# A change to a kernel

A Trainium2 kernel in Tile. Each change is traced through the code before it is run; then its result is given, and at the end why.

## The inputs

From the reference program:

~~~python
D_MODEL = 1024
BATCH = 1
SEQ = 512
DEPTH = 2
GRID_W = 64
CTX_LEN = 256
NORM_EPS = 1e-6
N_MOD = 6
POOL_WINDOWS = (2, 4, 8, 16)
POOL_GROUP = 64
POOL_WIDTH = POOL_GROUP * len(POOL_WINDOWS)
N_HEADS = 8
N_KV_HEADS = 2
HEAD_DIM = 64
Q_PER_KV = N_HEADS // N_KV_HEADS
ATTN_WIDTH = N_HEADS * HEAD_DIM
KV_WIDTH = N_KV_HEADS * HEAD_DIM
Q_BLOCK = 128
ROPE_THETA = 10000.0
HG_HEADS = 4
HG_DK = 64
HG_DV = 64
HG_WIDTH = HG_HEADS * HG_DK
HG_CHUNK = 16
D_FF = ((8 * D_MODEL + 3 * 256 - 1) // (3 * 256)) * 256
IN_SIZES = (POOL_WIDTH,
            ATTN_WIDTH, KV_WIDTH, KV_WIDTH,
            HG_WIDTH, HG_WIDTH,
            HG_WIDTH, HG_WIDTH,
            HG_WIDTH,
            D_MODEL, D_MODEL, D_MODEL)
IN_WIDTH = sum(IN_SIZES)
IN_SPLITS = tuple(int(s) for s in np.cumsum(IN_SIZES)[:-1])
kernel_name = "hybrid_pool_gqa_hgrn2_dit_trunk"
_drawn_inputs = setup_inputs
def setup_inputs(seed: int = 0) -> dict:
    key = jax.random.key(seed)
    ks = jax.random.split(key, 24)
    f32 = jnp.float32
    nrm = lambda k, shape, s: jax.random.normal(k, shape, f32) * s
    return {
        'x': nrm(ks[0], (BATCH, SEQ, D_MODEL), 1.0),
        'c': nrm(ks[1], (BATCH, D_MODEL), 1.0),
        'ctx': nrm(ks[2], (BATCH, CTX_LEN, D_MODEL), 1.0),
        'c_ctx': nrm(ks[3], (D_MODEL,), 1.0),
        'w_ada': nrm(ks[4], (DEPTH, D_MODEL, N_MOD * D_MODEL), 0.5 * D_MODEL ** -0.5),
        'b_ada': nrm(ks[5], (DEPTH, N_MOD * D_MODEL), 0.01),
        'norm1_w': 1.0 + nrm(ks[6], (DEPTH, D_MODEL), 0.02),
        'w_in': nrm(ks[7], (DEPTH, D_MODEL, IN_WIDTH), D_MODEL ** -0.5),
        'pool_w': nrm(ks[8], (DEPTH, len(POOL_WINDOWS), POOL_GROUP, POOL_GROUP), POOL_GROUP ** -0.5),
        'pool_scale': 1.0 + nrm(ks[9], (DEPTH, POOL_WIDTH), 0.1),
        'q_norm_w': 1.0 + nrm(ks[10], (DEPTH, HEAD_DIM), 0.02),
        'k_norm_w': 1.0 + nrm(ks[11], (DEPTH, HEAD_DIM), 0.02),
        'hg_lb_logits': nrm(ks[12], (DEPTH, 2, HG_WIDTH), 0.5),
        'hg_norm_w': 1.0 + nrm(ks[13], (DEPTH, HG_DV), 0.02),
        'w_branch_pool': nrm(ks[14], (DEPTH, POOL_WIDTH, D_MODEL), POOL_WIDTH ** -0.5),
        'w_branch_attn': nrm(ks[15], (DEPTH, ATTN_WIDTH, D_MODEL), ATTN_WIDTH ** -0.5),
        'w_branch_hg': nrm(ks[16], (DEPTH, HG_WIDTH, D_MODEL), HG_WIDTH ** -0.5),
        'w_out': nrm(ks[17], (DEPTH, D_MODEL, D_MODEL), D_MODEL ** -0.5),
        'norm2_w': 1.0 + nrm(ks[18], (DEPTH, D_MODEL), 0.02),
        'w_ffn_in': nrm(ks[19], (DEPTH, D_MODEL, 2 * D_FF), D_MODEL ** -0.5),
        'w_ffn_out': nrm(ks[20], (DEPTH, D_FF, D_MODEL), D_FF ** -0.5),
    }
def setup_inputs(seed=0):
    import zlib
    import numpy as np
    out = dict(_drawn_inputs(seed))
    spreads = {}
    factors = {'ctx': 5.298,
     'b_ada': 3.652,
     'norm1_w': 6.532,
     'pool_scale': 2.673,
     'q_norm_w': 8.0,
     'k_norm_w': 8.0,
     'hg_norm_w': 8.0,
     'norm2_w': 6.79}
    for name, (base, spread) in spreads.items():
        noise = np.random.default_rng([zlib.crc32(name.encode()), seed]).standard_normal(out[name].shape)
        drawn = base * np.exp(spread * noise) if base else spread * noise
        out[name] = jnp.asarray(drawn.astype(out[name].dtype))
    for name, factor in factors.items():
        out[name] = (out[name] * factor).astype(out[name].dtype)
    return out
~~~

## The kernel

This version passes the check below. Parts that the changes do not touch are left out, as marked.

~~~python
from contextlib import ExitStack
import concourse.bass as bass
import concourse.tile as tile
from concourse import mybir
from concourse._compat import with_exitstack
F32 = mybir.dt.float32
F32R = mybir.dt.float32r
I32 = mybir.dt.int32
U8 = mybir.dt.uint8
AF = mybir.ActivationFunctionType
ALU = mybir.AluOpType
AX = mybir.AxisListType
PSUM = bass.MemoryType.PSUM
P = 128
SEQ = 512
CTX = 256
TOK = SEQ + CTX
D = 1024
KD = D // P
DEPTH = 2
NH = 8
NKV = 2
HD = 64
D_FF = 2816
NF = D_FF // P
FPARTS = ((0, 8), (8, 7), (15, 7))
EPS = 1e-6
LAT = (0, SEQ)
CT = (SEQ, TOK)
N_CM = 34
# ... lines 31 to 40 stand in the diff
def K(k):
    return C.get(f"{k}@{LAYER[0]}", C[k])
POOL_WINDOWS = (2, 4, 8, 16)
def view(t, p0, n, off, dims):
    a = t[:]
    ps = a.ap[0][0]
# ... lines 47 to 52 left out
def trunk_kernel(ctx: ExitStack, tc: tile.TileContext, io):
    nc = tc.nc
    cst = ctx.enter_context(tc.tile_pool(name="cst", bufs=1))
    pg = ctx.enter_context(tc.tile_pool(name="pg", bufs=NG))
    pw = ctx.enter_context(tc.tile_pool(name="pw", bufs=1))
    pt = ctx.enter_context(tc.tile_pool(name="pt", bufs=1))
    ps = ctx.enter_context(tc.tile_pool(name="ps", bufs=1, space=PSUM))
    dr = ctx.enter_context(tc.tile_pool(name="dr", bufs=1, space=bass.MemoryType.DRAM))
    def gt(name, shape=(P, 2, TOK), dtype=F32):
        return pg.tile(list(shape), dtype, tag="G", name=name)
    def t2(name, n, dtype=F32):
        return pt.tile([P, n], dtype, tag="t2", name=name, bufs=K("t2"), padded_shape=[P, 512])
    def t3(name):
        return pt.tile([P, TOK], F32, tag="t3", name=name, bufs=K("t3"))
    def gate_tile(name, n=TOK):
        return pt.tile([P, n], F32, tag="gate", name=name, bufs=3, padded_shape=[P, TOK + 32])
    def pd(name):
        return ps.tile([P, 512], F32, tag="d", name=name, bufs=2)
    def pm(name):
        return ps.tile([P, 1024], F32, tag="m", name=name, bufs=2)
    def px(k, name):
# ... lines 74 to 82 stand in the diff
    cs = cst.tile([P, KD, 2], F32, name="cs")
# ... lines 84 to 99 stand in the diff
        mstage = pg.tile([P, 7, P], F32, tag="G", name="mstage", padded_shape=[P, 12, P])
        nc.gpsimd.dma_start(mstage, io["masks"])
        nc.vector.tensor_copy(masks, mstage)
        for name, shape in (
            ("rcos", [P, 4, HD]),
# ... lines 105 to 112 stand in the diff
        t = pt.tile([P, n], F32, tag="rs_t", name="rs_t", bufs=3)
        nc.vector.tensor_scalar(x, ss, scale, EPS, ALU.mult, ALU.add)
        nc.vector.tensor_scalar(y, x.bitcast(I32), 1, None, ALU.logical_shift_right)
        nc.vector.tensor_scalar(y, y, -1.0, float(0x5F3759DF), ALU.mult, ALU.add)
        yf = y.bitcast(F32)
        for _ in range(3):
            nc.vector.scalar_tensor_tensor(t, yf, -0.5, yf, ALU.mult, ALU.mult)
            nc.vector.tensor_tensor(t, t, x, ALU.mult)
            nc.vector.scalar_tensor_tensor(yf, t, 1.5, yf, ALU.add, ALU.mult)
        return yf
    def ada_chunk(l, c, nvec):
        rt = pt.tile([P, 32 * nvec], F32, tag="ada_r", name="ada_r", bufs=2, padded_shape=[P, 64])
        for g in range(4):
            acc = pt.tile([P, nvec * 256], F32, tag="acc", name="acc", bufs=1, padded_shape=[P, 512])
            acc = acc.rearrange("p (v c) -> p v c", v=nvec)
            for kh in range(4):
                w = pw.tile([P, 2, 256], F32, tag="wr", name="wa", bufs=NWR)
                nc.sync.dma_start(w, io["w_ada"][l, 4 * c + g][:, kh * 512 : (kh + 1) * 512])
                for k in range(2):
                    kk = 2 * kh + k
# ... lines 133 to 142 left out
            tp = t2("ada_t", nvec * 256)
# ... lines 144 to 170 left out
    def tick(us):
        if ada_jobs:
            ada_time[0] += us
            while ada_jobs and ada_time[0] >= K("ada"):
                ada_time[0] -= K("ada")
                if next(ada_jobs[0], True):
                    ada_jobs.pop(0)
    def ada_drain(n):
        while len(ada_jobs) > n:
            run(ada_jobs.pop(0))
    ada = [cst.tile([P, 2, 48], F32, tag=f"ada{l}", name=f"ada{l}") for l in range(DEPTH)]
    amul = [cst.tile([P, 2, 2, KD], F32, tag=f"amul{l}", name=f"amul{l}") for l in range(DEPTH)]
    def modmul(l, n, nvec):
        sc = 8 if n == 0 else 32
        nc.vector.scalar_tensor_tensor(
            amul[l][:, n, 0:nvec, :],
            ada[l][:, 0:nvec, sc : sc + 8],
            1.0,
            normw[:, l, n, :].unsqueeze(1).to_broadcast([P, nvec, KD]),
            ALU.add,
            ALU.mult,
# ... lines 192 to 198 stand in the diff
        nt = w // P
        acc = pt.tile([P, 256], F32, tag="nacc", name="nacc", bufs=3)
        for d in range(KD):
            if d >= KD - ntail:
                yield
            if d == 0:
                nc.scalar.activation(acc, xsl(x, d, a, b), AF.Square)
            else:
                sq = pt.tile([P, 256], F32, tag="tq", name="nsq", bufs=K("tq"))
                nc.scalar.activation(sq, xsl(x, d, a, b), AF.Square)
                nc.vector.tensor_tensor(acc, acc, sq, ALU.add)
        yield
        ss = pm("nrm_t")[:, 0:nt]
        for j in range(nt):
            nc.tensor.matmul(
                ss[:, j : j + 1], acc[:, j * P : (j + 1) * P], ones, start=True, stop=True
# ... lines 215 to 228 stand in the diff
                r[:, j : j + 1].to_broadcast([P, P]),
                ident,
                start=True,
                stop=True,
# ... lines 233 to 248 stand in the diff
            for d in range(KD):
                shift(h[d][:, 0, a:b], h[d][:, 1, a:b], ts[d], ada[l][:, v, sh + d : sh + d + 1])
    def shift(hi, lo, t, sh):
        nc.scalar.activation(hi, t, AF.Identity, bias=sh)
        nc.vector.scalar_tensor_tensor(lo, t, sh, hi.bitcast(F32), ALU.add, ALU.subtract)
    def split(hi, lo, src, eng=None):
        nc.scalar.copy(hi, src)
        (eng or nc.vector).tensor_tensor(lo, src, hi.bitcast(F32), ALU.subtract)
    nld = [0]
    def pool_lo():
        k = K("wlq" if wide[0] else "wlp")
        return k and nld[0] % k == 0
    def load_w(src, kc, ncol=P):
        pad = [P, 1024 // ncol, ncol]
        hp = pad[1] // 2
        hi = pw.tile([P, kc, ncol], F32R, tag="wh", name="wh", bufs=3, padded_shape=pad)
        lo = pw.tile([P, kc, ncol], F32R, tag="wl", name="wl", bufs=3, padded_shape=pad)
        for k in range(0, kc, hp):
            n = min(hp, kc - k)
            raw = pw.tile([P, n, ncol], F32, tag="wr", name="wr", bufs=NWR, padded_shape=[P, hp, ncol])
# ... lines 269 to 273 left out
    def dgroup(wts, acts, grp, evac, ticks=True):
        s, e = grp
        wide[1] += 1
        o = (po if wide[0] and wide[1] % 2 else pd)("dn")
        nk = len(wts)
        for i, (w, a) in enumerate(zip(wts, acts)):
            for j in range(3):
                nc.tensor.matmul(
                    o[:, : e - s],
                    w[1] if j == 2 else w[0],
                    (a[1] if j == 1 else a[0])[:, s:e],
                    start=(i == 0 and j == 0),
                    stop=(i == nk - 1 and j == 2),
                )
        evac(o[:, : e - s], s, e)
        if ticks:
            tick((e - s) * nk * 3 / 2400)
    def E(c):
        return nc.gpsimd if c == "p" else nc.vector
# ... lines 293 to 303 stand in the diff
                st[0] += c
    def chain(*gens):
        for g in gens:
            yield from g
    def dense_g(wts, acts, groups, evac):
        for g in groups:
            dgroup(wts, acts, g, evac)
# ... lines 311 to 317 stand in the diff
        def advance():
            for n in list(pend):
                if next(n, 0) == 0:
                    pend.remove(n)
        for n in norms:
            next(n)
        for g, n in zip(groups, norms):
            for wts, acts, ev in tail:
                dgroup(wts, acts, g, ev, False)
# ... lines 327 to 335 stand in the diff
                if g in jg:
                    dgroup(wts, acts, g, ev, False)
                    advance()
    def wk(hl, n):
        return [(hl[0][:, k], hl[1][:, k]) for k in range(n)]
    def ak(tiles):
        return [(t[:, 0], t[:, 1]) for t in tiles]
    lbs = cst.tile([P, 2, 4], F32, name="lbs")
    def lower_bounds():
        lbl = pt.tile([P, DEPTH, 4], F32, tag="tq", name="lb", bufs=K("tq"), padded_shape=[P, DEPTH, P])
        nc.gpsimd.dma_start(lbl, io["lb"])
        m = pt.tile([P, 4], F32, tag="lbm", name="lbm")
        e = pt.tile([P, 2, 4], F32, tag="lbe", name="lbe")
        s = pt.tile([P, 4], F32, tag="lbsum", name="lbsum")
        nc.vector.tensor_tensor(m, lbl[:, 0], lbl[:, 1], ALU.max)
        nc.vector.tensor_tensor(e, lbl, m.unsqueeze(1).to_broadcast([P, 2, 4]), ALU.subtract)
        nc.scalar.activation(e, e, AF.Exp)
        nc.vector.tensor_tensor(s, e[:, 0], e[:, 1], ALU.add)
# ... lines 354 to 384 stand in the diff
            tp[:, 0:16].rearrange("p (j v) -> p v j", v=2),
            b_ada[:, 0, sl].unsqueeze(1).to_broadcast([P, 2, 8]),
            ALU.add,
        )
        if c:
            modmul(0, 0, 2)
    def layer(l, x, carry):
        LAYER[0] = l
        last = l == DEPTH - 1
        qgroups = [LAT] if last else [CT, LAT]
        agroups = [CT, LAT]
        halves = [(0, 256), (256, SEQ)]
        thirds = [CT] + halves
        two = halves if last else thirds
        qtok = SEQ if last else TOK
        nqt = qtok // P
        h = [gt(f"h{l}_{d}", dtype=F32R) for d in range(KD)]
        ha = ak(h)
        qkn = cst.tile([P, 2, HD], F32, tag="qkn", name="qkn")
# ... lines 404 to 410 stand in the diff
            f2 = gt("f2")
            jobs = []
            for dirn in range(2):
                def ev(o, s, e, dirn=dirn):
                    lb = lbs[:, 0, 2 * dirn + j : 2 * dirn + j + 1]
                    ol = lbs[:, 1, 2 * dirn + j : 2 * dirn + j + 1]
                    f = f2[:, 1 - dirn, s:e]
                    k = k2[:, dirn, s:e]
                    nc.scalar.activation(f, o, AF.Sigmoid)
                    nc.scalar.activation(k, o, AF.Sigmoid, scale=-1.0)
# ... lines 421 to 432 stand in the diff
        def hg_proj_g(j, res):
            yield from chain(*(dense_g(*jb) for jb in hg_proj(j, res)))
        chunk_sets = [(0, 4)] if last else [(0, 4), (4, 2)]
        def hg_mix(j, qd, q2, k2, f2):
            at = gt("at", [P, 2, 6, P])
            for lev in range(8):
                m = 1 << (lev - 1) if lev else 0
                if lev:
                    km = t3("km")
                    nc.scalar.copy(
                        km[:, :qtok].rearrange("p (b q i) -> p b q i", q=2, i=m),
                        view(k2, 0, P, 0, [[2 * m, qtok // (2 * m)], [TOK + m, 2], [1, m]]),
                    )
                for c0, cn in chunk_sets:
                    o = pm("lv")
                    for c in range(c0, c0 + cn):
                        for hh in range(2):
                            r = slice(64 * hh, 64 * hh + 64)
                            tok = slice(c * P, (c + 1) * P)
# ... lines 452 to 461 left out
                    src = o.rearrange("p (h c t) -> p h c t", h=2, c=4)[:, :, :cn]
                    dst = at[:, :, c0 : c0 + cn]
                    if lev:
                        mk = masks[:, lev - 1].unsqueeze(1).unsqueeze(1).to_broadcast([P, 2, cn, P])
                        nc.vector.copy_predicated(dst, mk, src)
                    else:
                        nc.scalar.copy(dst, src)
                    yield 0.5
# ... lines 470 to 472 left out
                nq2 = qtok // (2 * m)
                oq = view(q2, 0, P, 0, [[2 * m, nq2], [TOK + m, 2], [1, m]])
                iq = view(f2, 0, P, m, [[2 * m, nq2], [TOK - m, 2], [0, m]])
                E(K("oq")).tensor_tensor(oq, oq, iq, ALU.mult)
                for a, pa in ((0, 1), (1, 0)):
                    ok = view(k2, 0, P, a * (TOK + m), [[2 * m, nb2], [1, m]])
                    ik = view(f2, 0, P, pa * TOK + pa * m, [[2 * m, nb2], [0, m]])
                    E(K(f"ok{a}")).tensor_tensor(ok, ok, ik, ALU.mult)
                pv = view(f2, 0, P, 0, [[TOK, 2], [2 * m, nb2]])
                pv1 = view(f2, 0, P, m, [[TOK, 2], [2 * m, nb2]])
                E(K("f2")).tensor_tensor(pv, pv, pv1, ALU.mult)
# ... lines 484 to 492 stand in the diff
                    for c in range(c0, c0 + cn):
                        oo = (a * 4 + c - c0) * P
                        nc.tensor.transpose(o[:, oo : oo + P], k2[:, a, c * P : (c + 1) * P], ident)
# ... lines 496 to 501 stand in the diff
                        oo = (a * 4 + c - c0) * P
                        nc.tensor.matmul(
                            u[:, oo : oo + P],
                            kt[:, a, c],
                            hv[:, c, j * P : (j + 1) * P],
# ... lines 507 to 509 left out
                        us[a, c] = (u, oo)
                yield 1.5
                for a, order in ((0, (4, 5, 0, 1, 2, 3)), (1, (5, 4, 3, 2, 1, 0))):
                    for i in range(5):
                        c, cnext = order[i], order[i + 1]
                        if not c0 <= c < c0 + cn:
                            continue
                        u_, oo = us[a, c]
                        for hh in range(2):
                            r = slice(64 * hh, 64 * hh + 64)
                            src = u_[r, oo + 64 * hh : oo + 64 * hh + 64]
                            dst = st[r, a, cnext, r]
# ... lines 522 to 528 left out
            for c0, cn in chunk_sets:
                w = cn * P
                o = po("hgo")
                for c in range(c0, c0 + cn):
                    oo = slice((c - c0) * P, (c - c0 + 1) * P)
                    first = True
                    for a in range(2):
                        if (a, c) in ((0, 4), (1, 5)):
                            continue
                        nc.tensor.matmul(
                            o[:, oo],
                            st[:, a, c],
                            q2[:, 1 - a, c * P : (c + 1) * P],
                            start=first,
                            stop=False,
                        )
                        first = False
                    for hh in range(2):
                        nc.tensor.matmul(
                            o[64 * hh : 64 * hh + 64, oo],
                            hv[:, c, j * P + 64 * hh : j * P + 64 * hh + 64],
                            at[:, hh, c],
                            start=False,
# ... lines 552 to 589 stand in the diff
                sg = t2("sg", 512)
                nc.scalar.activation(sg[:, : e - s], o, AF.Silu)
                dst = hg32[0][:, j, s:e]
                nc.vector.tensor_tensor(dst, dst, sg[:, : e - s], ALU.mult)
            yield from dense_g(wk(cm(6 + j), KD), ha, qgroups, ev)
        def tm_weights(i):
            out = []
            for kp in range(2):
                hl = load_w(io["w_tm"][l, i, kp], 4, 256)
                out += [(hl[0][:, k], hl[1][:, k]) for k in range(4)]
            return out
        def tm(wts, t):
            o = pd("tm")
            for k in range(KD):
                for jj in range(3):
                    lhs = h[k][:, 1 if jj == 1 else 0, t * P : (t + 1) * P]
                    nc.tensor.matmul(
                        o[:, :256],
                        lhs,
                        wts[k][1 if jj == 2 else 0],
# ... lines 610 to 613 left out
        def qk_norm(o, nh, t, which):
            w = nh * HD
            n = f"qk{which}"
            sq = pt.tile([P, w], F32, tag="tq", name="qsq", bufs=K("tq"), padded_shape=[P, 256])
            nc.scalar.activation(sq, o, AF.Square)
            ss = pt.tile([P, nh], F32, tag=n + "ss", name="qss", bufs=2)
# ... lines 620 to 642 left out
        def tm_hv():
            wts = tm_weights(0)
            for t in (4, 5, 0, 1, 2, 3):
                o = tm(wts, t)
                nc.scalar.copy(hv[:, t], o[:, 0:256])
                yield 4.4
        def tm_kv():
            wts = tm_weights(1)
            for t in (4, 5, 0, 1, 2, 3):
                o = tm(wts, t)
                vv = o[:, 128:256].rearrange("p (g k) -> p g k", g=NKV)
                nc.scalar.copy(vhl[:, t, :, 0:HD], vv)
                nc.vector.tensor_tensor(
                    vhl[:, t, :, HD:P], vv, vhl[:, t, :, 0:HD].bitcast(F32), ALU.subtract
                )
                kv = qk_norm(o[:, 0:128], NKV, t, 1)
                kh = pt.tile([P, NKV, 2, 2, HD], F32R, tag="kh", name="kh", bufs=K("kh"))
                bc = kv.unsqueeze(2).to_broadcast([P, NKV, 2, HD])
                nc.scalar.copy(kh[:, :, 0], bc)
                nc.vector.tensor_tensor(kh[:, :, 1], bc, kh[:, :, 0].bitcast(F32), ALU.subtract)
                tp = px(K("trt"), "ktr")
                for g in range(NKV):
                    for a in range(2):
                        oo = (2 * g + a) * P
                        nc.tensor.transpose(
                            tp[:, oo : oo + P],
                            kh[:, g, a].rearrange("p d k -> p (d k)").bitcast(F32),
                            ident,
                        )
                for g in range(NKV):
                    nc.scalar.copy(
                        kab[g][:, :, t * P : (t + 1) * P],
                        tp[:, g * 256 : g * 256 + 256].rearrange("p (a t) -> p a t", a=2),
                    )
                yield 4.9
        def tm_q(hq):
            qt.extend([gt(f"qt{2 * hq + i}", [P, 2, TOK], F32R) for i in range(2)])
            wts = tm_weights(2 + hq)
            for t in range(nqt):
                o = tm(wts, t)
                q = qk_norm(o[:, :256], NH // 2, t, 0)
                qh = pt.tile([P, NH // 2, 2, HD], F32R, tag="kh", name="qh", bufs=K("kh"))
                split(qh[:, :, 0], qh[:, :, 1], q)
                tp = px(K("trt"), "qtr")
                for hd in range(NH // 2):
                    nc.tensor.transpose(
                        tp[:, hd * P : (hd + 1) * P],
                        qh[:, hd].rearrange("p d k -> p (d k)").bitcast(F32),
                        ident,
                    )
                for i in range(2):
                    nc.scalar.copy(
                        qt[2 * hq + i][:, :, t * P : (t + 1) * P],
                        tp[:, i * 256 : (i + 1) * 256].rearrange("p (a t) -> p a t", a=2),
                    )
                yield 4.9
# ... lines 699 to 708 left out
        def attn_pair(i):
# ... lines 710 to 712 left out
            for hh in range(2):
# ... lines 714 to 717 left out
                for t0, nt, k0, nk in units:
                    nkeys = nk * P
                    pts = [gt("ptp", [P, 2, 3, 256], F32R) for _ in range((nk + 2) // 3)]
                    for t in range(t0, t0 + nt):
# ... lines 722 to 743 left out
                        se = K("scale")[ntile[0] % len(K("scale"))]
# ... lines 745 to 749 left out
                        for b, k1 in enumerate(range(0, nk, 3)):
                            kn = min(3, nk - k1)
                            nptr[0] += 1
                            tp = px(K("ptt")[nptr[0] % len(K("ptt"))], "ptr")
# ... lines 754 to 777 left out
                    dst = a32[r, t0 * P : t0 * P + w]
# ... lines 779 to 781 left out
        def pool_tile(n_):
            return pg.tile([P, TOK + 32], F32, tag="G", name=n_, padded_shape=[P, 2 * TOK])
        segs = [(LAT, 0)] if last else [(LAT, 0), (CT, SEQ + 16)]
        pus = []
        def pool_proj(j):
            u = gate_tile("pu", TOK + 32)
            for (s, e), off in segs:
                nc.gpsimd.memset(u[:, off : off + 8], 0.0)
                nc.gpsimd.memset(u[:, off + 8 + e - s : off + 16 + e - s], 0.0)
            offs = dict((s, off) for (s, _), off in segs)
            pus.append(u)
            yield from dense_g(
                wk(cm(8 + j), KD), ha, qgroups,
                lambda o, s, e: nc.scalar.copy(u[:, offs[s] + 8 : offs[s] + 8 + e - s], o),
            )
        def pool_branch():
# ... lines 798 to 800 left out
            for j in range(2):
# ... lines 802 to 807 left out
                def sh(dst, src, a, b, rows, margin):
                    E(K("pb")).tensor_tensor(
                        dst[rows, margin : n - margin],
                        src[rows, margin + a : n - margin + a],
                        src[rows, margin + b : n - margin + b],
                        ALU.add,
                    )
                sh(sa, u, -1, 0, lo, 1)
                if j == 0:
                    E(K("pb")).tensor_copy(sb[0:64, 8 : n - 8], sa[0:64, 8 : n - 8])
# ... lines 818 to 821 left out
                    E(K("pb")).tensor_copy(sb[0:64, 8 : n - 8], sa[0:64, 8 : n - 8])
                    sh(sb, sa, -4, 4, hi, 8)
                for (s, e), off in segs:
                    ii = slice(off + 8, off + 8 + e - s)
                    E(K("pb")).tensor_scalar(
                        sb[:, off + 16 : off + e - s],
                        sb[:, off + 16 : off + e - s],
                        prc[:, j, 0:1],
                        None,
                        ALU.mult,
                    )
                    for p_, c_ in ((off + 8, 1), (off + e - s, 9)):
                        E(K("pb")).tensor_tensor(
                            sb[:, p_ : p_ + 8], sb[:, p_ : p_ + 8], prc[:, j, c_ : c_ + 8], ALU.mult
                        )
                    E(K("pb")).tensor_tensor(sb[:, ii], sb[:, ii], u[:, ii], ALU.subtract)
# ... lines 838 to 841 left out
                    nc.scalar.activation(
                        sa[:, ii], o[:, : e - s], AF.Copy, scale=pscale[:, l, j : j + 1]
                    )
                    split(out[:, 0, s:e], out[:, 1, s:e], sa[:, ii], E(K("sp")))
                outs.append(out)
            return outs
        def gate(d, b, raw, out, tag="gate"):
            if tag == "t3":
                sg = t3("gate")
            else:
                sg = gate_tile("gate")
            out.append(sg)
            f = AF.Identity if raw else AF.Sigmoid
            yield from dense_g(
                wk(cm(10 + 3 * d + b), KD), ha, qgroups,
                lambda o, s, e: nc.scalar.activation(sg[:, s:e], o, f),
# ... lines 858 to 880 stand in the diff
                nc.gpsimd.dma_start(xs[:, 2 * i : 2 * i + 2, :], x[i][:, :, :SEQ])
# ... lines 882 to 898 stand in the diff
            split(hgo[j][:, 0, :qtok], hgo[j][:, 1, :qtok], hg32[0][:, j, :qtok], E(K("sp")))
        attn_split((2, 3))
        pouts = pool_branch()
        bacts = [ak(pouts), ak(ao), ak(hgo)]
        y = []
        y32 = []
        def y_split(d, s, e):
            if d == len(y):
                y.append(gt(f"y{d}", dtype=F32R))
            split(y[d][:, 0, s:e], y[d][:, 1, s:e], y32[d // 2][:, d % 2, s:e])
        for d in range(KD):
            gates = early
            if d == 1 and not last:
                ada_jobs.extend(
# ... lines 913 to 921 left out
            for b, (k0, kn) in ((2, (6, 2)), (1, (2, 4)), (0, (0, 2))):
# ... lines 923 to 925 left out
                def ev(o, s, e, sg=sg):
# ... lines 927 to 938 left out
                E(K("ysum")[0]).tensor_tensor(yd, gates[0][:, s:e], gates[1][:, s:e], ALU.add)
                E(K("ysum")[1]).tensor_tensor(yd, yd, gates[2][:, s:e], ALU.add)
# ... lines 941 to 951 left out
        def resid(x, d, gcol):
            def ev(o, s, e):
# ... lines 954 to 966 left out
        first = [(ld(), acts, ev) for ld, acts, ev in wo[:3]]
# ... lines 968 to 974 left out
        h2 = [gt(f"h2{l}_{d}", dtype=F32R) for d in range(KD)]
        h2a = ak(h2)
        def ffn_jobs(f0, fn, g):
            jobs = []
# ... lines 979 to 992 left out
        for f0, fn in FPARTS:
            g = []
            if f0 == 0:
                jobs = []
# ... lines 997 to 1000 left out
                jobs = jobs[3:]
            else:
                jobs = ffn_jobs(f0, fn, g)
# ... lines 1004 to 1006 left out
            def ldo(d):
                src = io["w_f2"][l, f0 * KD * P * P + d * fn * P * P :][: fn * P * P]
                return wk(load_w(src.rearrange("(p c) -> p c", p=P), fn), fn)
            def evo(d):
                r = resid(x, d, 40)
                def ev(o, s, e):
# ... lines 1013 to 1017 left out
            if f0 + fn == NF and not last:
                carry = out_jobs[5:]
# ... lines 1020 to 1027 left out
    x, carry = xt, []
    for l in range(DEPTH):
        x, carry = layer(l, x, carry)
def _consts():
# ... lines 1032 to 1052 left out
    c["rsin"] = np.ascontiguousarray(sin.reshape(4, P, HD).transpose(1, 0, 2))
    rc = np.zeros((P, 2, 17), f)
    for gi, w in enumerate(POOL_WINDOWS):
# ... lines 1056 to 1058 left out
        rc[64 * (gi % 2) : 64 * (gi % 2) + 64, gi // 2] = np.concatenate([[f(1) / f(w)], r[:8], r[-8:]])[None]
    c["prc"] = rc
    return c
def _layout(inp):
    import numpy as np
    def ct(w, kt):
        l, k, n = w.shape
        return w.reshape(l, kt, P, n // P, P).transpose(0, 3, 2, 1, 4).reshape(l, n // P, P, kt * P)
    a = {}
    xx = np.concatenate([inp["x"][0], inp["ctx"][0]], 0)
    a["xT"] = xx.T.reshape(KD, P, TOK).transpose(1, 0, 2)
    a["cvec"] = np.stack([inp["c"][0], inp["c_ctx"]], -1).reshape(KD, P, 2).transpose(1, 0, 2)
    a["b_ada"] = inp["b_ada"].reshape(DEPTH, 48, P).transpose(2, 0, 1)
    a["normw"] = np.stack([inp["norm1_w"], inp["norm2_w"]], 1).reshape(DEPTH, 2, KD, P).transpose(3, 0, 1, 2)
# ... lines 1073 to 1078 stand in the diff
    for j in range(2):
        order += [zf + j, zb + j, hq + j]
    order += [hg, hg + 1, po, po + 1]
    for d in range(KD):
        order += [gp + d, gp + 8 + d, gp + 16 + d]
    a["w_cm"] = wi[:, order]
    w = inp["w_in"]
    tm = np.stack([w[:, :, c : c + 256] for c in (1280, 768, 256, 512)], 1)
    a["w_tm"] = tm.reshape(DEPTH, 4, 2, 4, P, 256).transpose(0, 1, 2, 4, 3, 5).reshape(DEPTH, 4, 2, P, 1024)
    a["w_br"] = ct(np.concatenate([inp["w_branch_pool"], inp["w_branch_attn"], inp["w_branch_hg"]], 1), KD)
    a["w_o"] = ct(inp["w_out"], KD)
    f1 = ct(inp["w_ffn_in"], KD)
    a["w_f1"] = f1[:, [i + NF * b for i in range(NF) for b in range(2)]]
    w2 = inp["w_ffn_out"]
    a["w_f2"] = np.concatenate(
        [ct(w2[:, f0 * P : (f0 + fn) * P], fn).reshape(DEPTH, -1) for f0, fn in FPARTS], 1
    )
    pw = np.zeros((DEPTH, 2, P, P), np.float32)
    for gi in range(4):
        r = slice(64 * (gi % 2), 64 * (gi % 2) + 64)
# ... lines 1099 to 1106 left out
def kernel(**inputs):
# ... lines 1108 to 1112 left out
    io = {
        k: nc.dram_tensor(k + "_dram", v.shape, mybir.dt.from_np(v.dtype), kind="ExternalInput").ap()
        for k, v in arrays.items()
    }
    io["out"] = nc.dram_tensor("out_dram", (P, KD, SEQ), F32, kind="ExternalOutput").ap()
# ... lines 1118 to 1122 left out
~~~

## The check

Each version is built for the chip and then run in the instruction-level simulator with its race detector on. The run must end, and the outputs must be finite and agree with the reference within bounds. A version can fail by a data race, a semaphore race, a deadlock, NaN or inf, wrong values, a read of memory that it has not written, or a refusal by the build. The simulator fills memory that was never written with NaN and refuses most reads of bytes that still belong to an earlier tile. Tile gives a tile its slot at its first write; tiles of one tag take their slots in the order in which the code first writes them, while other ready work may be reordered; a deadlock over slots is found when the kernel is built. The race detector takes semaphore waits and drains, with what follows from them, as order. Queue order serves between TensorE's matmuls and transposes, except in the row-tile case below; on another engine it does not order a compute instruction's write after an earlier compute instruction's read, whatever the distance. It also counts as data races, when nothing orders them, two engines on one PSUM bank and 32-partition quadrant, reads included; two matmuls from different row tiles of one tiling mode into one bank and quadrant; and two Pool instructions in which different Q7 cores both read or both write the same 16 partitions, the cores being counted from each operand's start partition. A wait on an engine's compute instruction covers its earlier compute instructions. Most reads of SBUF or PSUM bytes last written under another tensor's name are refused, padding included.

## Change 1, to the kernel above

~~~diff
--- before.py
+++ after.py
@@ -31,10 +31,11 @@
 NG = 21
 NWR = 4
 C = dict(
+    tail=0, hgc="v",
     scale="vap", wlp=2, rope="vvvvv", oq="p", ok0="p", ok1="v", f2="v",
     w1=92.0, w2=40.0, w3=34.0, w4=18.0, m1=15.0, m2=15.0, a3=70.0, a4=70.0,
     order1="vk1", order2="q0", order3="q1", t3=4, tq=3, t2=2, nm=6, kh=2,
-    trt="t", ptt="t", pvt="t", pb="v", sp="v", ysum="vv", ada=4.4, hgt="t", lvb=2, wlq=0, kmv="a", eg=3, ndn=0,
+    trt="t", ptt="t", pvt="t", pb="v", sp="v", ysum="vv", ada=4.4, hgt="t", lvb=2, wlq=0, kmv="a", eg=3, o1="vkj", ORD=("q0", "Q1", "pP", "ttt"), f1=1.0, f2s=1.0, f3=1.0, f4=1.0, h1=0, h2=0, h3=0, h4=0,
 )
 C.update({"ysum": "pv", "w3@1": 28, "w2@1": 50, "pb@0": "p", "w4@1": 24, "ok1@1": "p"})
 LAYER = [0]
@@ -74,9 +75,9 @@
         return {"t": po, "d": pd, "m": pm}[k](name)
     def po(name):
         return ps.tile([P, 512], F32, tag="t", name=name, bufs=2)
-    def const(name, shape, dtype=F32):
+    def const(name, shape, dtype=F32, eng=None):
         t = cst.tile(list(shape), dtype, tag=name, name=name)
-        nc.gpsimd.dma_start(t, io[name])
+        (eng or nc.gpsimd).dma_start(t, io[name])
         return t
     cvec = cst.tile([P, KD, 2], F32, tag="cvec", name="cvec")
     nc.sync.dma_start(cvec, io["cvec"])
@@ -84,16 +85,20 @@
     nc.scalar.activation(cs, cvec, AF.Silu)
     ones = cst.tile([P, 1], F32, name="ones")
     nc.vector.memset(ones, 1.0)
+    halfsel = cst.tile([P, 2], F32, name="halfsel")
+    nc.vector.memset(halfsel, 0.0)
+    nc.vector.memset(halfsel[0:64, 0:1], 1.0)
+    nc.vector.memset(halfsel[64:P, 1:2], 1.0)
     xt = []
     for i in range(KD // 2):
-        t = gt(f"x0_{i}")
-        nc.sync.dma_start(t, io["xT"][:, 2 * i : 2 * i + 2, :])
-        xt.append(t)
+        xt.append(gt(f"x0_{i}"))
+    def load_x(s, e):
+        for i, t in enumerate(xt):
+            nc.sync.dma_start(t[:, :, s:e], io["xT"][:, 2 * i : 2 * i + 2, s:e])
+    load_x(*CT)
     ident = const("ident", [P, P])
     b_ada = const("b_ada", [P, DEPTH, 48])
     normw = const("normw", [P, DEPTH, 2, KD])
-    hgn = const("hgn", [P, DEPTH])
-    pscale = const("pscale", [P, DEPTH, 2])
     masks = cst.tile([P, 7, P], U8, name="masks_u8")
     late = {}
     def load_late():
@@ -105,8 +110,10 @@
             ("rsin", [P, 4, HD]),
             ("prc", [P, 2, 17]),
             ("sel", [P, P]),
+            ("hgn", [P, DEPTH]),
+            ("pscale", [P, DEPTH, 2]),
         ):
-            late[name] = const(name, shape)
+            late[name] = const(name, shape, eng=nc.sync)
     def rsqrt(ss, n, scale):
         x = pt.tile([P, n], F32, tag="rs_x", name="rs_x", bufs=3)
         y = pt.tile([P, n], I32, tag="rs_y", name="rs_y", bufs=3)
@@ -192,7 +199,6 @@
         )
     def xsl(x, d, a, b):
         return x[d // 2][:, d % 2, a:b]
-    rbs = []
     def norm(l, n, x, h, grp, ntail):
         a, b = grp
         w = b - a
@@ -215,14 +221,7 @@
             )
         r = rsqrt(ss, nt, 1.0 / D)
         yield
-        first = ntail == 0
-        if not first:
-            rb = pm("nrm_b")[:, 0:256]
-        else:
-            if not rbs:
-                big = pm("nrm_b")
-                rbs.extend(big[:, i : i + 256] for i in (512, 256, 0))
-            rb = rbs.pop()
+        rb = pm("nrm_b")[:, 0:256]
         for j in range(nt):
             nc.tensor.matmul(
                 rb[:, j * P : (j + 1) * P],
@@ -233,16 +232,18 @@
             )
         v = 1 if a >= SEQ else 0
         sh = 0 if n == 0 else 24
+        first = l == 0 and n == 0 and v
         ts = []
+        if first:
+            yield
         for d in range(KD):
             xd = xsl(x, d, a, b)
             t = xd if first else pt.tile([P, w], F32, tag="tq", name="nt", bufs=K("tq"), padded_shape=[P, 256])
+            ts.append(t)
             nc.vector.scalar_tensor_tensor(
                 t, xd, amul[l][:, n, v, d : d + 1], rb[:, :w], ALU.mult, ALU.mult
             )
-            if first:
-                ts.append(t)
-            else:
+            if not first:
                 shift(h[d][:, 0, a:b], h[d][:, 1, a:b], t, ada[l][:, v, sh + d : sh + d + 1])
         if first:
             yield
@@ -293,11 +294,15 @@
     def run(gen):
         for _ in gen:
             pass
-    def weave(*streams):
-        live = [[0.0, total, gen] for gen, total in streams]
+    def weave(*streams, hp=0):
+        live = [[0.0, total, gen, i == 0] for i, (gen, total) in enumerate(streams)]
         while live:
             st = min(live, key=lambda s: s[0] / s[1])
-            c = next(st[2], None)
+            if st[3] and hp:
+                with tc.high_priority(hp):
+                    c = next(st[2], None)
+            else:
+                c = next(st[2], None)
             if c is None:
                 live.remove(st)
             else:
@@ -311,7 +316,7 @@
             yield (g[1] - g[0]) * len(wts) * 3 / 2400
     def dense(wts, acts, groups, evac):
         run(dense_g(wts, acts, groups, evac))
-    def boundary(tail, head, norm_of, groups, hooks=()):
+    def boundary(tail, head, norm_of, groups):
         tail = [(ld(), acts, ev) for ld, acts, ev in tail]
         norms = [norm_of(g, len(tail)) for g in groups]
         pend = []
@@ -327,9 +332,6 @@
                 next(n)
                 advance()
             pend.append(n)
-        for hook in hooks:
-            hook()
-            advance()
         head = head()
         for g in groups:
             for wts, acts, jg, ev in head:
@@ -354,31 +356,31 @@
         nc.vector.reciprocal(s, s)
         nc.vector.tensor_tensor(lbs[:, 0], e[:, 1], s, ALU.mult)
         nc.vector.tensor_tensor(lbs[:, 1], e[:, 0], s, ALU.mult)
-    def ada_first(c, part, acc):
-        acc.append(pd("ada_p"))
-        for g in (2 * part, 2 * part + 1):
-            for kh in range(2):
-                w = pg.tile([P, 4, 256], F32, tag="G", name="wa0", padded_shape=[P, 6, 256])
-                nc.sync.dma_start(w, io["w_ada"][0, 4 * c + g][:, kh * 1024 : (kh + 1) * 1024])
-                for k in range(4):
-                    kk = 4 * kh + k
-                    nc.tensor.matmul(
-                        acc[part][0:2, (g % 2) * 256 : (g % 2 + 1) * 256],
-                        cs[:, kk, :],
-                        w[:, k],
-                        start=(kk == 0),
-                        stop=(kk == KD - 1),
-                    )
-        if part == 0:
-            return
+    def ada_first(c):
+        acc = pd("ada_p")
+        for k in range(KD):
+            w = pg.tile([P, 4, 256], F32, tag="G", name="wa0", padded_shape=[P, 6, 256])
+            nc.sync.dma_start(w, io["w_ada0"][c, k])
+            for g in range(4):
+                nc.tensor.matmul(
+                    acc[32 * g : 32 * g + 2, 0:256],
+                    cs[:, k, :],
+                    w[:, g],
+                    start=(k == 0),
+                    stop=(k == KD - 1),
+                    tile_position=(0, 32 * g),
+                )
         tp = po("ada_t")
-        for hf in range(2):
-            row = t2("ada_r", 512)
-            nc.scalar.copy(row[0:2], acc[hf][0:2])
-            for j in range(4):
-                nc.tensor.transpose(
-                    tp[:, (4 * hf + j) * 2 : (4 * hf + j) * 2 + 2], row[0:2, j * P : (j + 1) * P], ident[0:2, 0:2]
-                )
+        row = t2("ada_r", 256)
+        for g in range(4):
+            r = slice(32 * g, 32 * g + 2)
+            if g % 2:
+                nc.vector.tensor_copy(row[r], acc[r, 0:256])
+            else:
+                nc.scalar.copy(row[r], acc[r, 0:256])
+            for j in range(2):
+                i = 2 * (2 * g + j)
+                nc.tensor.transpose(tp[:, i : i + 2], row[r, j * P : (j + 1) * P], ident[r, r])
         sl = slice(8 * c, 8 * c + 8)
         nc.vector.tensor_tensor(
             ada[0][:, :, sl],
@@ -404,7 +406,7 @@
         nc.gpsimd.dma_start(qkn, io["qkn"][:, l])
         def cm(i):
             return load_w(io["w_cm"][l, i], KD)
-        def hg_proj(j, res):
+        def hg_proj(j, res, before=None):
             qd = gt("qd")
             q2 = gt("q2")
             k2 = gt("k2")
@@ -421,12 +423,16 @@
                     if l:
                         nc.vector.tensor_scalar(f, f, ol, lb, ALU.mult, ALU.add)
                         nc.vector.tensor_scalar(k, k, ol, None, ALU.mult)
+                if before:
+                    before[dirn]()
                 jobs.append((wk(cm(3 * j + dirn), KD), ha, agroups, ev))
             def evq(o, s, e):
                 nc.scalar.copy(qd[:, 0, s:e], o)
                 nc.vector.tensor_tensor(q2[:, 0, s:e], f2[:, 0, s:e], qd[:, 0, s:e], ALU.mult)
                 nc.vector.tensor_tensor(q2[:, 1, s:e], f2[:, 1, s:e], qd[:, 0, s:e], ALU.mult)
                 nc.vector.tensor_tensor(qd[:, 1, s:e], k2[:, 0, s:e], k2[:, 1, s:e], ALU.add)
+            if before:
+                before[2]()
             jobs.append((wk(cm(3 * j + 2), KD), ha, qgroups, evq))
             res += [qd, q2, k2, f2]
             return jobs
@@ -484,9 +490,6 @@
             pc = pt.tile([P, 2, 6], F32, tag="pc", name="pc", bufs=2)
             nc.vector.tensor_copy(pc, view(f2, 0, P, 0, [[TOK, 2], [P, 6]]))
             kt = gt("kt", [P, 2, 6, P])
-            st = gt("st", [P, 2, 6, P])
-            nc.gpsimd.memset(st, 0.0)
-            us = {}
             for c0, cn in ((4, 2), (0, 4)):
                 o = pm("ktp")
                 for a in range(2):
@@ -496,6 +499,11 @@
                 nc.scalar.copy(
                     kt[:, :, c0 : c0 + cn], o.rearrange("p (a c t) -> p a c t", a=2, c=4)[:, :, :cn]
                 )
+            yield 0.7
+            st = gt("st", [P, 2, 6, P])
+            nc.gpsimd.memset(st, 0.0)
+            us = {}
+            for c0, cn in ((4, 2), (0, 4)):
                 u = pm("u")
                 for a in range(2):
                     for c in range(c0, c0 + cn):
@@ -552,38 +560,39 @@
                             stop=True,
                         )
                 yield 1.0
-                o32 = t2("o32", 512)
-                nc.scalar.copy(o32[:, :w], o[:, :w])
-                tp = px(K("hgt"), "hgt")
-                for c in range(cn):
-                    nc.tensor.transpose(
-                        tp[:, c * P : (c + 1) * P], o32[:, c * P : (c + 1) * P], ident
-                    )
-                yield 0.5
-                sq = t2("hsq", 512)
-                nc.scalar.activation(sq[:, :w], tp[:, :w], AF.Square)
-                ss = pt.tile([P, 8], F32, tag="hss", name="hss", bufs=2)
-                nc.vector.tensor_reduce(
-                    ss[:, : 2 * cn], sq[:, :w].rearrange("p (c k) -> p c k", k=HD), AX.X, ALU.add
-                )
-                r = rsqrt(ss[:, : 2 * cn], 2 * cn, 1.0 / HD)
-                on = t2("on", 512)
-                nc.vector.tensor_tensor(
-                    on[:, :w].rearrange("p (c k) -> p c k", k=HD),
-                    tp[:, :w].rearrange("p (c k) -> p c k", k=HD),
-                    r.unsqueeze(2).to_broadcast([P, 2 * cn, HD]),
-                    ALU.mult,
-                )
-                tb = px(K("hgt"), "hgb")
-                for c in range(cn):
-                    nc.tensor.transpose(tb[:, c * P : (c + 1) * P], on[:, c * P : (c + 1) * P], ident)
                 if not hg32:
                     hg32.append(gt("hg32"))
-                s = c0 * P
-                nc.scalar.activation(
-                    hg32[0][:, j, s : s + w], tb[:, :w], AF.Copy, scale=hgn[:, l : l + 1]
+                dst = hg32[0][:, j, c0 * P : c0 * P + w]
+                nc.scalar.copy(dst, o[:, :w])
+                if K("tail"):
+                    tails.append(hg_norm(dst, cn))
+                else:
+                    yield from hg_norm(dst, cn)
+        tails = []
+        def hg_norm(o, cn):
+            w = cn * P
+            sq = t2("hsq", 512)
+            nc.scalar.activation(sq[:, :w], o, AF.Square)
+            yield 0.5
+            ss = px(K("hgt"), "hss")[:, : 2 * cn]
+            for c in range(cn):
+                nc.tensor.matmul(
+                    ss[:, 2 * c : 2 * c + 2], sq[:, c * P : (c + 1) * P], halfsel, start=True, stop=True
                 )
-                yield 0.5
+            r = rsqrt(ss, 2 * cn, 1.0 / HD)
+            rw = t2("hrw", 512)
+            src = r.unsqueeze(2).to_broadcast([P, 2 * cn, HD])
+            rv = rw[:, :w].rearrange("p (c k) -> p c k", k=HD)
+            if K("hgc") == "a":
+                nc.scalar.copy(rv, src)
+            else:
+                E(K("hgc")).tensor_copy(rv, src)
+            yield 0.5
+            rb = px(K("hgt"), "hgb")
+            for c in range(cn):
+                nc.tensor.transpose(rb[:, c * P : (c + 1) * P], rw[:, c * P : (c + 1) * P], ident)
+            nc.vector.scalar_tensor_tensor(o, o, hgn[:, l : l + 1], rb[:, :w], ALU.mult, ALU.mult)
+            yield 0.5
         hg32 = []
         def hg_gate(j):
             def ev(o, s, e):
@@ -858,23 +867,38 @@
             )
         pr = [[], []]
         early = []
-        hooks = []
-        if l == 0:
-            sc, sh = [], []
-            def hook_sh():
-                ada_first(0, 0, sh)
-                ada_first(0, 1, sh)
-            hooks = [lambda: ada_first(1, 0, sc), lambda: ada_first(1, 1, sc), hook_sh]
-        def head_proj():
+        def head_proj(before=None):
             return [
                 (w, acts, thirds if groups == agroups else halves, ev)
-                for w, acts, groups, ev in hg_proj(0, pr[0])
+                for w, acts, groups, ev in hg_proj(0, pr[0], before)
             ]
+        def start():
+            n = [norm(l, 0, x, h, g, 0) for g in thirds]
+            next(n[0])
+            next(n[0])
+            next(n[0])
+            ada_first(1)
+            next(n[0])
+            ada_first(0)
+            jobs = head_proj((lambda: next(n[0], 0), lambda: 0, lambda: load_x(*halves[0])))
+            load_x(*halves[1])
+            steps = {
+                (0, 0): (0, 0), (0, 1): (1,), (0, 2): (1,),
+                (1, 0): (1,),  (1, 1): (2,), (1, 2): (2, 2),
+            }
+            for gi, g in enumerate(thirds):
+                for ji, (wts, acts, jg, ev) in enumerate(jobs):
+                    dgroup(wts, acts, g, ev, False)
+                    for i in steps.get((gi, ji), ()):
+                        next(n[i], 0)
         wide[0] = False
-        boundary(carry, head_proj, lambda g, k: norm(l, 0, x, h, g, k), thirds, hooks)
+        if l == 0:
+            start()
+        else:
+            boundary(carry, head_proj, lambda g, k: norm(l, 0, x, h, g, k), thirds)
         if l == 0:
             load_late()
-        rcos, rsin, prc = (late[k] for k in ("rcos", "rsin", "prc"))
+        rcos, rsin, prc, hgn, pscale = (late[k] for k in ("rcos", "rsin", "prc", "hgn", "pscale"))
         if l:
             xs = dr.tile([P, KD, SEQ], F32, name="xs")
             for i in range(KD // 2):
@@ -882,17 +906,28 @@
         hv = gt("hv", [P, 6, 256])
         vhl = gt("vhl", [P, 6, NKV, P], F32R)
         kab = [gt(f"kab{i}", [P, 2, TOK], F32R) for i in range(NKV)]
-        one = {
-            "v": tm_hv, "k": tm_kv, "1": lambda: hg_proj_g(1, pr[1]), "q": lambda: tm_q(0), "0": lambda: hg_gate(0),
+        items = {
+            "v": (lambda: tm_hv(), 26),
+            "k": (lambda: tm_kv(), 28),
+            "j": (lambda: hg_proj_g(1, pr[1]), 23.4 if not last else 20.8),
+            "q": (lambda: tm_q(0), 4.9 * nqt),
+            "Q": (lambda: tm_q(1), 4.9 * nqt),
+            "0": (lambda: hg_gate(0), 0.01 * qtok),
+            "1": (lambda: hg_gate(1), 0.01 * qtok),
+            "p": (lambda: pool_proj(0), 0.01 * qtok),
+            "P": (lambda: pool_proj(1), 0.01 * qtok),
+            "g": (lambda: gate(0, len(early), True, early, "gate"), 0.01 * qtok),
+            "t": (lambda: gate(0, len(early), True, early, "t3"), 0.01 * qtok),
         }
-        weave((hg_mix(0, *pr[0]), K("m1")), (chain(*(one[c]() for c in K("order1"))), K("w1")))
-        weave((hg_mix(1, *pr[1]), K("m2")), (chain(*(one[c]() for c in K("order2"))), K("w2")))
-        one.update({"q": lambda: tm_q(1), "1": lambda: hg_gate(1)})
-        weave((chain(attn_pair(0), attn_pair(1)), K("a3")), (chain(*(one[c]() for c in K("order3"))), K("w3")))
+        def fill(order, scale):
+            return chain(*(items[c][0]() for c in order)), sum(items[c][1] for c in order) * scale
+        weave((hg_mix(0, *pr[0]), 15), fill(K("o1"), K("f1")), hp=K("h1"))
+        weave((hg_mix(1, *pr[1]), 15), fill(K("ORD")[0], K("f2s")), hp=K("h2"))
+        weave((chain(attn_pair(0), attn_pair(1)), 70), fill(K("ORD")[1], K("f3")), hp=K("h3"))
         attn_split((0, 1))
-        weave((chain(attn_pair(2), attn_pair(3)), K("a4")), (chain(*(pool_proj(j) for j in range(2))), K("w4")))
-        for b in range(3):
-            run(gate(0, b, True, early, "t3" if b < K("eg") else "gate"))
+        weave((chain(attn_pair(2), attn_pair(3)), 70), fill(K("ORD")[2], K("f4")), hp=K("h4"))
+        for c in K("ORD")[3]:
+            run(items[c][0]())
         wide[0] = True
         hgo = [gt(f"hgo{j}", dtype=F32R) for j in range(2)]
         for j in range(2):
@@ -1073,6 +1108,9 @@
     a["w_ada"] = (
         inp["w_ada"].reshape(DEPTH, KD, P, 24, 256).transpose(0, 3, 2, 1, 4).reshape(DEPTH, 24, P, KD * 256)
     )
+    a["w_ada0"] = (
+        inp["w_ada"][0, :, : 2 * D].reshape(KD, P, 2, D).transpose(2, 0, 1, 3).reshape(2, KD, P, D)
+    )
     wi = ct(inp["w_in"], KD)
     po, hq, zf, zb, hg, gp = 0, 8, 12, 14, 16, 18
     order = []
~~~

### Trace

1. The hunks, in order.
- Constants: `C` gains `tail`, `hgc`, `o1`, `ORD`, `f1`, `f2s`, `f3`, `f4`, `h1`..`h4`.
- `const` gains `eng`. `halfsel` [P,2] is new. The x load is split by columns into `load_x`. `hgn` and `pscale` move to `load_late`.
- `norm`: `rbs` goes, and every group takes its own `pm("nrm_b")`. `first` now means layer 0, first norm, context group, with an extra `yield`.
- `weave` gains `hp`. `boundary` loses `hooks`.
- `ada_first(c)`: four column tiles in one "d" bank, transposes into one "t" bank, 16 "G" weight tiles in all.
- `hg_proj` gains `before`. `st` is allocated later in `hg_mix`. `hg_norm` replaces the transpose-normalise-transpose block and uses "t" banks and t2 tiles.
- `start()` replaces `boundary` in layer 0. `items`/`fill` replace `one`. `w_ada0` is a new input.

2. `halfsel`: a full memset, then `halfsel[0:64, 0:1]` and `halfsel[64:P, 1:2]`, all on VectorE over one tile before any reader. Each starts at partition 0 or 64. With `sq` [128 features, 128 tokens] as the stationary operand, column 0 sums features 0..63 and column 1 sums 64..127. The output is [token, 2], which matches the 2·cn columns of `ss`. It closes.

3. `hg_norm` arithmetic: `rw` holds [token, (c, 64-wide half)]. Its 128×128 transpose gives [feature, token] with r by half, and `o` is multiplied by `hgn` and `rb`. One PSUM operand and one SBUF tensor are legal for VectorE. `o` is the slice of `hg32` just written by `nc.scalar.copy(dst, o[:, :w])`. It closes. `tail=0` leaves the `yield from` branch, so `tails` stays empty.

4. `w_ada0` layout: `[0, :, :2D]` reshaped to (KD, P, 2, D) and transposed (2,0,1,3) gives [c, k, p, 1024]. `w[:, g]` is the 256-column block g of chunk c. Output columns g*256+j*128 go to transpose column pair 2*(2g+j), the order of 8 feature tiles × 2 vectors. The indices agree.

5. `ada_first` banks. The matmuls go to `acc[32*g : 32*g+2, 0:256]` with `tile_position=(0, 32 * g)`. They share a row tile and differ in column tile, and each quadrant has its own accumulation bits, so `start=(k == 0)` in quadrant g does not clear another's (the Trainium skill, PSUM page: groups in different quadrants of one bank are independent). The reads alternate ScalarE on quadrants 0 and 2 with VectorE on 1 and 3, so no quadrant is shared.

6. The transposes: `nc.tensor.transpose(tp[:, i : i + 2], row[r, ...], ident[r, r])` with r starting at 0, 32, 64, 96. Is that several row tiles into one bank? The contraction is over 2 partitions at 32g, so the row groups differ, while `tp` is one bank over all quadrants. The PSUM page says different row tiles may not write one bank together. The transposes of g=1 wait for the VectorE copy of g=1, which writes other partitions of `row` than g=0's transposes read. Whether some conservative dependency on `row` orders them is not printed. This stays open as a possible race.

7. `start()`, generator `n[0]` (CT, `ntail=0`). The condition `d >= KD - ntail` is d >= 8, so there is no yield in the square loop. Yields: 1 after the squares, 2 after `rsqrt`, 3 at the first `if first: yield`, 4 after the multiplies, then the shifts and the end. `start` calls next three times, then `ada_first(1)`, which runs `modmul(0, 0, 2)`, then the fourth next, which reads `amul`. Then `ada_first(0)` provides the shift. `before[0]` runs the fifth next, which writes `h[d][:, 0, 512:768]` and the lo plane. So h for CT is complete before the first `dgroup`, and the order is right.

8. Generator `n[1]` (columns 0:256, v=0, `first` False). Yields: 1 after the squares, 2 after `rsqrt`; the third next emits `rb`, the multiplies and every `shift`, and ends. So three steps are needed before any reader of `h[d][:, :, 0:256]`. All lines of `norm` are printed, so no further or missing yield is hidden.

9. When do these three steps fall? `steps`: (0,0): (0,0), (0,1): (1,), (0,2): (1,), (1,0): (1,). The loop runs `dgroup(wts, acts, g, ev, False)` first, and then `next(n[i], 0)`.
- (0,0): dgroup on CT, then n[0] twice; it is already exhausted, so nothing is done.
- (0,1): dgroup on CT, then n[1] step 1, the squares.
- (0,2): dgroup on CT, then n[1] step 2, `rsqrt`.
- (1,0): `dgroup` on g = (0, 256) comes first, with `(a[1] if j == 1 else a[0])[:, s:e]` as moving operand, that is `h[k][:, 0/1, 0:256]`. Only then does n[1] step 3 write those columns.
So the first job of the second third reads h one step too early.

10. Could anything else have written `h[d][:, :, 0:256]`? `h` is fresh from `gt(f"h{l}_{d}", dtype=F32R)`. Before (1,0) the only writer is `shift` for CT, columns 512:768. `load_x(*halves[0])` writes `xt`, not `h`. Could Tile put the write first? Dependencies follow the traced order, so the later write is ordered after the read. No line closes it.

11. What do those bytes hold? "G" has 21 slots. First writes run 4 x tiles, 16 `wa0`, then 8 h tiles. One h tile takes a fresh slot and the other seven slots came from `wa0`, whose 4×256 fp32 cover the first 4096 bytes. Plane 0, columns 0:256, is bytes 0..1023. So the read meets bytes last written under `wa0`, or unwritten ones in the fresh slot. Either is refused as a read.

12. The third group, for contrast: n[2] has (1,1) once and (1,2) twice, three steps before (2,0). It is complete in time, so only n[1] is late.

13. `fill` orders: "vkj", then "q0", "Q1", "pP"; "ttt" is run without `fill`. Layer 0 `pr[1]` is filled by "j" before `hg_mix(1)` unpacks it. `gate(0, len(early), ...)` is evaluated when its generator is made, inside `run(items[c][0]())`, so b is 0, 1, 2. `load_late()` precedes the `late[k]` lookups. These close.

14. Weighing. The early read of `h[d][:, :, 0:256]` at step (1,0) is certain on every schedule: the code traces the read before the only write. The row-tile transposes are a possible race that rests on unseen dependency tracking. The forecast is a refused read of unwritten or foreign bytes.

Verdict before the run: it reads memory that it has not written, or goes out of bounds (chance of passing: 4 in 100).

### Result

The version failed with a data race.

~~~text
PsumBankConflict: PSUM bank conflict (core 0): PE WRITE(ada_t_205) and the earlier PE WRITE(ada_t_205) both use PSUM bank 6, partitions 0-31, and nothing orders them: the earlier instruction is PE instruction #38 and engine PE is only synchronized with PE instructions through #36. PSUM collision: two Tensor Engine matmuls from different row tiles (stationary operands at SBUF partitions 0 and 32, tiling mode 32x128) write the same PSUM bank quadrant (partitions 0-127 and 0-127) without ordering. The PE array runs different row tiles of one tiling mode concurrently; on trn2 this is NRT error 1004 (PSUM_COLLISION) at 4 or more fp32 columns per matmul and silently wrong sums at 1-2 columns.
Prior Instruction I-209 :  PE Matmult out=[dt.float32@ada_t_205_set+2:[[512, 128], [1, 2]]] in=[dt.float32@ident_90_set:[[128, 2], [1, 2]], dt.float32@ada_r_206_set+128:[[512, 2], [1, 128]]] start_tensor_calc=True stop_tensor_calc=True is_transpose=True tile_size=(32, 128) tile_position=(0, 0) 
Current Instruction I-211 :  PE Matmult wait:S[DVE_49]>=24 out=[dt.float32@ada_t_205_set+4:[[512, 128], [1, 2]]] in=[dt.float32@ident_90_set+4128:[[128, 2], [1, 2]], dt.float32@ada_r_206_set+16384:[[512, 2], [1, 128]]] start_tensor_calc=True stop_tensor_calc=True is_transpose=True tile_size=(32, 128) tile_position=(32, 0) 
~~~

## Trying a fix

Step 6 left this open: I-209 (SBUF partition 0) and I-211 (partition 32) write `ada_t_205`, bank 6, with PE synchronized only through #36. Each row tile needs its own bank, recycled after its reader. Step 9's late `n[1]` would fail next; its third step must precede (1,0).

~~~diff
--- before.py
+++ after.py
@@ -371,5 +371,4 @@
                     tile_position=(0, 32 * g),
                 )
-        tp = po("ada_t")
         row = t2("ada_r", 256)
         for g in range(4):
@@ -379,14 +378,14 @@
             else:
                 nc.scalar.copy(row[r], acc[r, 0:256])
+            tp = po("ada_t")
             for j in range(2):
-                i = 2 * (2 * g + j)
-                nc.tensor.transpose(tp[:, i : i + 2], row[r, j * P : (j + 1) * P], ident[r, r])
-        sl = slice(8 * c, 8 * c + 8)
-        nc.vector.tensor_tensor(
-            ada[0][:, :, sl],
-            tp[:, 0:16].rearrange("p (j v) -> p v j", v=2),
-            b_ada[:, 0, sl].unsqueeze(1).to_broadcast([P, 2, 8]),
-            ALU.add,
-        )
+                nc.tensor.transpose(tp[:, 2 * j : 2 * j + 2], row[r, j * P : (j + 1) * P], ident[r, r])
+            sl = slice(8 * c + 2 * g, 8 * c + 2 * g + 2)
+            nc.vector.tensor_tensor(
+                ada[0][:, :, sl],
+                tp[:, 0:4].rearrange("p (j v) -> p v j", v=2),
+                b_ada[:, 0, sl].unsqueeze(1).to_broadcast([P, 2, 2]),
+                ALU.add,
+            )
         if c:
             modmul(0, 0, 2)
@@ -884,5 +883,5 @@
             load_x(*halves[1])
             steps = {
-                (0, 0): (0, 0), (0, 1): (1,), (0, 2): (1,),
+                (0, 0): (1,), (0, 1): (1,), (0, 2): (1,),
                 (1, 0): (1,),  (1, 1): (2,), (1, 2): (2, 2),
             }
~~~

Each `g` now fills its own "t" tile, so a bank passes to another row tile only after VectorE has read it. Tag "t" keeps its two buffers, and each tile is consumed before the next is written, so no deadlock over slots is expected. `n[1]` now gets three steps before (1,0). The main risk is a later fault in left-out lines, such as how `resid` treats `xt`, whose context columns alone are now scaled in place. Chance of passing: 77 in 100.

The patched version passed the check.

The pass confirms the row-tile cure; the patched version was not run on a chip. "each tile is consumed before the next is written" is false: with `bufs=2`, g=1 may write before g=0's tile is read; only a reused slot waits. Nor does each row tile need a bank of its own: a wait between the writes also serves, as it does on a reused slot. One add became four. No run tested the `steps` edit alone, nor showed that "Step 9's late `n[1]` would fail next". The kept `(1, 0): (1,)` now does nothing.

## Why change 1 failed

The rule stands in the Trainium skill's PSUM page and in the message: different row tiles of one tiling mode may not write one bank quadrant unordered. On a chip this is harmful: for matmuls of 1 or 2 fp32 columns both sources report silently wrong sums rather than error 1004, and each transpose here writes 2 columns. Before the change, `row[0:2, ...]` with `ident[0:2, 0:2]` kept every transpose in row tile 0.

The trace in hindsight. Step 6 found the right lines and the right rule, then left the place open as "a possible race", asking whether "some conservative dependency on `row`" would order the transposes. Had the VectorE copy for g=1 waited for the transposes of g=0, the transposes of g=1, which wait for that copy, would have come after them. Yet step 6 itself notes that the copy writes other partitions than those transposes read, so nothing printed calls for such a wait, and the message shows that no order was there. Queue order serves between TensorE's matmuls and transposes, "except in the row-tile case below", as the check states. With r at 0, 32, 64 and 96 printed, step 6 should have leaned to a race.

Step 14 then ranked it second. Yet `start()` calls `ada_first(1)` before the first `dgroup`, so this fault is also met earlier.

The second fault, of steps 8 to 10, recounts correctly: n[1] needs three steps, gets two before `dgroup` at (1,0), and the third follows the read. It is in the failing version, but no run shows its symptom. In the patched version `(0, 0): (1,), (0, 1): (1,), (0, 2): (1,)` gives three steps in time. Step 11's slot assignment is likely, not shown.

To carry over. When small transposes or matmuls are moved to operands at partitions 32, 64 or 96, check whether their outputs share a PSUM bank and quadrant: waits on the copies that feed them order the TensorE writes of different row tiles of one tiling mode only if those copies are themselves ordered after the earlier writes.
